# Feed-forward section: addressing of the gate tiles for the GELU, and the GpSimd operation that fills the convolution halo

A Trainium2 kernel in raw Bass, reviewed for correctness before it was run.

## The reference

~~~python
import jax, jax.numpy as jnp
from jax import lax
import numpy as np
D_MODEL = 2048
BATCH = 1
SEQ = 256
DEPTH = 2
CHUNK = 64
N_MEM = 256
HEAD_DIM = 64
A_HEADS = 16
A_LEFT_CHUNKS = 8
A_BAND = (A_LEFT_CHUNKS + 1) * CHUNK
REL_CLIP = 128
B_HEADS = 16
B_KV_HEADS = 2
B_GROUP = B_HEADS // B_KV_HEADS
B_WINDOW = 128
B_LEFT_CHUNKS = B_WINDOW // CHUNK - 1
ROPE_THETA = 10000.0
A_W = A_HEADS * HEAD_DIM
B_QW = B_HEADS * HEAD_DIM
B_KW = B_KV_HEADS * HEAD_DIM
ATT_IN = 3 * A_W + B_QW + 2 * B_KW
ATT_OUT = A_W + B_QW
D_RNN = D_MODEL
RNN_BLOCKS = 16
RNN_BLOCK_W = D_RNN // RNN_BLOCKS
RNN_CONV = 4
LRU_C = 8.0
XA_HEADS = 4
XA_HEAD_DIM = 128
XA_W = XA_HEADS * XA_HEAD_DIM
D_FF = 5632
FFN_CONV = 3
EPS = 1e-6
N_ATT = (DEPTH + 1) // 2
N_REC = DEPTH // 2
kernel_name = "hybrid_chunked_relpos_swa_sink_rglru_convffn"
def rms_norm(x, g):
    xf = x.astype(jnp.float32)
    y = xf * lax.rsqrt(jnp.mean(xf * xf, axis=-1, keepdims=True) + EPS)
    return (y * g.astype(jnp.float32)).astype(x.dtype)
def causal_depthwise_conv(x, w, b):
    K = w.shape[0]
    S = x.shape[1]
    xp = jnp.pad(x, ((0, 0), (K - 1, 0), (0, 0)))
    y = b
    for k in range(K):
        y = y + xp[:, k:k + S] * w[k]
    return y
def rope(x, pos):
    half = x.shape[-1] // 2
    inv = ROPE_THETA ** (-jnp.arange(half, dtype=jnp.float32) / half)
    ang = pos.astype(jnp.float32)[:, None] * inv[None, :]
    cos = jnp.cos(ang)[None, :, None, :]
    sin = jnp.sin(ang)[None, :, None, :]
    xf = x.astype(jnp.float32)
    x1, x2 = xf[..., :half], xf[..., half:]
    return jnp.concatenate([x1 * cos - x2 * sin, x2 * cos + x1 * sin], axis=-1).astype(x.dtype)
def chunk_band(t, n_left):
    S = t.shape[1]
    nc = S // CHUNK
    band = (n_left + 1) * CHUNK
    tp = jnp.pad(t, ((0, 0), (n_left * CHUNK, 0), (0, 0), (0, 0)))
    idx = (jnp.arange(nc) * CHUNK)[:, None] + jnp.arange(band)[None, :]
    return jnp.take(tp, idx, axis=1)
def band_valid(nc, n_left):
    band = (n_left + 1) * CHUNK
    kpos = (jnp.arange(nc) * CHUNK)[:, None] + jnp.arange(band)[None, :] - n_left * CHUNK
    return kpos >= 0
def chunked_relpos_attention(q, k, v, rel_bias):
    B_, S, H, Dh = q.shape
    nc = S // CHUNK
    qc = q.reshape(B_, nc, CHUNK, H, Dh)
    kb = chunk_band(k, A_LEFT_CHUNKS)
    vb = chunk_band(v, A_LEFT_CHUNKS)
    s = jnp.einsum('bcqhd,bckhd->bhcqk', qc, kb).astype(jnp.float32) * (Dh ** -0.5)
    dist = (A_LEFT_CHUNKS * CHUNK + jnp.arange(CHUNK))[:, None] - jnp.arange(A_BAND)[None, :]
    dist = jnp.clip(dist, -REL_CLIP, REL_CLIP) + REL_CLIP
    bias = rel_bias[:, dist].astype(jnp.float32)
    s = s + bias[None, :, None]
    valid = band_valid(nc, A_LEFT_CHUNKS)
    s = jnp.where(valid[None, None, :, None, :], s, -1e30)
    p = jax.nn.softmax(s, axis=-1).astype(v.dtype)
    o = jnp.einsum('bhcqk,bckhd->bcqhd', p, vb)
    return o.reshape(B_, S, H * Dh)
def sliding_window_gqa_sinks(q, k, v, sinks):
    B_, S, H, Dh = q.shape
    nc = S // CHUNK
    qc = q.reshape(B_, nc, CHUNK, B_KV_HEADS, B_GROUP, Dh)
    kb = chunk_band(k, B_LEFT_CHUNKS)
    vb = chunk_band(v, B_LEFT_CHUNKS)
    s = jnp.einsum('bcqkgd,bcjkd->bkgcqj', qc, kb).astype(jnp.float32) * (Dh ** -0.5)
    valid = band_valid(nc, B_LEFT_CHUNKS)
    s = jnp.where(valid[None, None, None, :, None, :], s, -1e30)
    sink = sinks.astype(jnp.float32).reshape(B_KV_HEADS, B_GROUP)[None, :, :, None, None, None]
    sink = jnp.broadcast_to(sink, s.shape[:-1] + (1,))
    p = jax.nn.softmax(jnp.concatenate([s, sink], axis=-1), axis=-1)[..., :-1].astype(v.dtype)
    o = jnp.einsum('bkgcqj,bcjkd->bcqkgd', p, vb)
    return o.reshape(B_, S, H * Dh)
def attention_layer(h, pos, w_in, a_qn, a_kn, a_rel, b_qn, b_kn, b_sinks, w_out):
    B_, S, _ = h.shape
    proj = h @ w_in
    splits = [A_W, 2 * A_W, 3 * A_W, 3 * A_W + B_QW, 3 * A_W + B_QW + B_KW]
    a_q, a_k, a_v, b_q, b_k, b_v = jnp.split(proj, splits, axis=-1)
    a_q = rms_norm(a_q.reshape(B_, S, A_HEADS, HEAD_DIM), a_qn)
    a_k = rms_norm(a_k.reshape(B_, S, A_HEADS, HEAD_DIM), a_kn)
    a_v = a_v.reshape(B_, S, A_HEADS, HEAD_DIM)
    o_a = chunked_relpos_attention(a_q, a_k, a_v, a_rel)
    b_q = rope(rms_norm(b_q.reshape(B_, S, B_HEADS, HEAD_DIM), b_qn), pos)
    b_k = rope(rms_norm(b_k.reshape(B_, S, B_KV_HEADS, HEAD_DIM), b_kn), pos)
    b_v = b_v.reshape(B_, S, B_KV_HEADS, HEAD_DIM)
    o_b = sliding_window_gqa_sinks(b_q, b_k, b_v, b_sinks)
    return jnp.concatenate([o_a, o_b], axis=-1) @ w_out
def block_diag_linear(x, w, b):
    xb = x.reshape(x.shape[:-1] + (RNN_BLOCKS, RNN_BLOCK_W))
    y = jnp.einsum('bsni,nio->bsno', xb, w)
    return y.reshape(x.shape) + b
def rg_lru(x, ga_w, ga_b, gx_w, gx_b, lam):
    r = jax.nn.sigmoid(block_diag_linear(x, ga_w, ga_b).astype(jnp.float32))
    i = jax.nn.sigmoid(block_diag_linear(x, gx_w, gx_b).astype(jnp.float32))
    log_a = -LRU_C * r * jax.nn.softplus(-lam.astype(jnp.float32))
    a = jnp.exp(log_a)
    mult = jnp.sqrt(-jnp.expm1(2.0 * log_a))
    u = mult * i * x.astype(jnp.float32)
    def combine(c1, c2):
        a1, b1 = c1
        a2, b2 = c2
        return a1 * a2, a2 * b1 + b2
    _, hs = lax.associative_scan(combine, (a, u), axis=1)
    return hs.astype(x.dtype)
def rglru_layer(h, w_in, conv_w, conv_b, ga_w, ga_b, gx_w, gx_b, lam, w_out):
    proj = h @ w_in
    gate_br, rec_br = jnp.split(proj, [D_RNN], axis=-1)
    xr = causal_depthwise_conv(rec_br, conv_w, conv_b)
    y = rg_lru(xr, ga_w, ga_b, gx_w, gx_b, lam)
    return (jax.nn.gelu(gate_br) * y) @ w_out
def memory_cross_attention(h, memn, wq, wkv, qn, kn, wo):
    B_, S, _ = h.shape
    M = memn.shape[1]
    q = rms_norm((h @ wq).reshape(B_, S, XA_HEADS, XA_HEAD_DIM), qn)
    k, v = jnp.split(memn @ wkv, [XA_W], axis=-1)
    k = rms_norm(k.reshape(B_, M, XA_HEADS, XA_HEAD_DIM), kn)
    v = v.reshape(B_, M, XA_HEADS, XA_HEAD_DIM)
    s = jnp.einsum('bshd,bmhd->bhsm', q, k).astype(jnp.float32) * (XA_HEAD_DIM ** -0.5)
    p = jax.nn.softmax(s, axis=-1).astype(v.dtype)
    o = jnp.einsum('bhsm,bmhd->bshd', p, v).reshape(B_, S, XA_W)
    return o @ wo
def conv_ffn(h, w_up, conv_w, conv_b, w_down):
    u = causal_depthwise_conv(h @ w_up, conv_w, conv_b)
    val, gate = jnp.split(u, 2, axis=-1)
    return (jax.nn.gelu(gate) * val) @ w_down
def setup_inputs(seed: int = 0) -> dict:
    key = jax.random.key(seed)
    ks = iter(jax.random.split(key, 40))
    def nrm(shape, scale):
        return jax.random.normal(next(ks), shape, jnp.float32) * scale
    def gain(shape):
        return 1.0 + nrm(shape, 0.05)
    inp = {}
    inp["x"] = nrm((BATCH, SEQ, D_MODEL), 1.0)
    inp["mem"] = nrm((BATCH, N_MEM, D_MODEL), 1.0)
    inp["att_norm"] = gain((N_ATT, D_MODEL))
    inp["att_w_in"] = nrm((N_ATT, D_MODEL, ATT_IN), D_MODEL ** -0.5)
    inp["att_a_qnorm"] = gain((N_ATT, HEAD_DIM))
    inp["att_a_knorm"] = gain((N_ATT, HEAD_DIM))
    inp["att_a_relbias"] = nrm((N_ATT, A_HEADS, 2 * REL_CLIP + 1), 0.2)
    inp["att_b_qnorm"] = gain((N_ATT, HEAD_DIM))
    inp["att_b_knorm"] = gain((N_ATT, HEAD_DIM))
    inp["att_b_sinks"] = nrm((N_ATT, B_HEADS), 0.5)
    inp["att_w_out"] = nrm((N_ATT, ATT_OUT, D_MODEL), ATT_OUT ** -0.5)
    inp["rec_norm"] = gain((N_REC, D_MODEL))
    inp["rec_w_in"] = nrm((N_REC, D_MODEL, 2 * D_RNN), D_MODEL ** -0.5)
    inp["rec_conv_w"] = nrm((N_REC, RNN_CONV, D_RNN), RNN_CONV ** -0.5)
    inp["rec_conv_b"] = nrm((N_REC, D_RNN), 0.01)
    inp["rec_gate_a_w"] = nrm((N_REC, RNN_BLOCKS, RNN_BLOCK_W, RNN_BLOCK_W), RNN_BLOCK_W ** -0.5)
    inp["rec_gate_a_b"] = nrm((N_REC, D_RNN), 0.01)
    inp["rec_gate_x_w"] = nrm((N_REC, RNN_BLOCKS, RNN_BLOCK_W, RNN_BLOCK_W), RNN_BLOCK_W ** -0.5)
    inp["rec_gate_x_b"] = nrm((N_REC, D_RNN), 0.01)
    u = jax.random.uniform(next(ks), (N_REC, D_RNN), jnp.float32, 0.9, 0.999)
    a0 = u ** (1.0 / LRU_C)
    inp["rec_lambda"] = jnp.log(a0) - jnp.log1p(-a0)
    inp["rec_w_out"] = nrm((N_REC, D_RNN, D_MODEL), D_RNN ** -0.5)
    inp["mem_norm"] = gain((D_MODEL,))
    inp["xa_norm"] = gain((DEPTH, D_MODEL))
    inp["xa_wq"] = nrm((DEPTH, D_MODEL, XA_W), D_MODEL ** -0.5)
    inp["xa_wkv"] = nrm((DEPTH, D_MODEL, 2 * XA_W), D_MODEL ** -0.5)
    inp["xa_qnorm"] = gain((DEPTH, XA_HEAD_DIM))
    inp["xa_knorm"] = gain((DEPTH, XA_HEAD_DIM))
    inp["xa_wo"] = nrm((DEPTH, XA_W, D_MODEL), XA_W ** -0.5)
    inp["ffn_norm"] = gain((DEPTH, D_MODEL))
    inp["ffn_w_up"] = nrm((DEPTH, D_MODEL, 2 * D_FF), D_MODEL ** -0.5)
    inp["ffn_conv_w"] = nrm((DEPTH, FFN_CONV, 2 * D_FF), FFN_CONV ** -0.5)
    inp["ffn_conv_b"] = nrm((DEPTH, 2 * D_FF), 0.01)
    inp["ffn_w_down"] = nrm((DEPTH, D_FF, D_MODEL), D_FF ** -0.5)
    return inp
def reference(x, mem, att_norm, att_w_in, att_a_qnorm, att_a_knorm, att_a_relbias,
              att_b_qnorm, att_b_knorm, att_b_sinks, att_w_out,
              rec_norm, rec_w_in, rec_conv_w, rec_conv_b, rec_gate_a_w, rec_gate_a_b,
              rec_gate_x_w, rec_gate_x_b, rec_lambda, rec_w_out,
              mem_norm, xa_norm, xa_wq, xa_wkv, xa_qnorm, xa_knorm, xa_wo,
              ffn_norm, ffn_w_up, ffn_conv_w, ffn_conv_b, ffn_w_down):
    pos = jnp.arange(x.shape[1], dtype=jnp.int32)
    memn = rms_norm(mem, mem_norm)
    for layer in range(DEPTH):
        i = layer // 2
        if layer % 2 == 0:
            x = x + attention_layer(rms_norm(x, att_norm[i]), pos, att_w_in[i],
                                    att_a_qnorm[i], att_a_knorm[i], att_a_relbias[i],
                                    att_b_qnorm[i], att_b_knorm[i], att_b_sinks[i], att_w_out[i])
        else:
            x = x + rglru_layer(rms_norm(x, rec_norm[i]), rec_w_in[i], rec_conv_w[i], rec_conv_b[i],
                                rec_gate_a_w[i], rec_gate_a_b[i], rec_gate_x_w[i], rec_gate_x_b[i],
                                rec_lambda[i], rec_w_out[i])
        x = x + memory_cross_attention(rms_norm(x, xa_norm[layer]), memn, xa_wq[layer], xa_wkv[layer],
                                       xa_qnorm[layer], xa_knorm[layer], xa_wo[layer])
        x = x + conv_ffn(rms_norm(x, ffn_norm[layer]), ffn_w_up[layer], ffn_conv_w[layer],
                         ffn_conv_b[layer], ffn_w_down[layer])
    return x
_drawn_inputs = setup_inputs
def setup_inputs(seed=0):
    import zlib
    import numpy as np
    out = dict(_drawn_inputs(seed))
    spreads = {}
    factors = {'att_norm': 3.0,
     'att_a_qnorm': 8.0,
     'att_a_knorm': 7.784,
     'att_b_qnorm': 8.0,
     'att_b_knorm': 8.0,
     'att_b_sinks': 8.0,
     'rec_gate_a_b': 64.0,
     'rec_gate_x_b': 48.557,
     'mem_norm': 4.37,
     'xa_norm': 7.169,
     'xa_qnorm': 7.465,
     'xa_knorm': 7.555,
     'ffn_conv_b': 4.67}
    for name, (base, spread) in spreads.items():
        noise = np.random.default_rng([zlib.crc32(name.encode()), seed]).standard_normal(out[name].shape)
        drawn = base * np.exp(spread * noise) if base else spread * noise
        out[name] = __import__('jax').numpy.asarray(drawn.astype(out[name].dtype))
    for name, factor in factors.items():
        out[name] = (out[name] * factor).astype(out[name].dtype)
    return out
~~~

## The kernel before

This version passed the check below.

Parts that the change does not touch are left out, as marked.

~~~python
import concourse.bass as bass
from concourse import mybir
from contextlib import ExitStack
import numpy as np
P = 128
D_MODEL, SEQ, N_MEM = 2048, 256, 256
KT = D_MODEL // P
TT = SEQ // P
CHUNK, HEAD_DIM = 64, 64
A_HEADS, B_HEADS, B_KV_HEADS, REL_CLIP = 16, 16, 2, 128
XA_HEADS, XA_DIM = 4, 128
XA_W = XA_HEADS * XA_DIM
A_W = A_HEADS * HEAD_DIM
D_FF = 5632
FT = D_FF // P
X_PARTS = (0, 1, 2, 4, 6, 8, 12, 16)
EPS = 1e-6
LRU_C = 8.0
SLOTS = 4
UE = 1024
COLS = 512
NEG = -1e30
SQ = 32
TOK_DOWN = FT // 2
X_TURNS = {1: (0, 0), 2: (0, 1), 9: (1, 0), 10: (1, 1)}
U_FULL = KT // 2
U_BLOCK = KT // 4
U_XA_OUT = XA_HEADS // 4
U_DOWN = FT // 4
N_BLOCKS = D_MODEL // (2 * P)
N_TOK = 8 * U_FULL + U_FULL // 2
N_MEMP = 4 * U_FULL
N_OUT = N_BLOCKS * U_BLOCK
N_XQ, N_XO = 2 * XA_HEADS, N_BLOCKS * U_XA_OUT
N_UP, N_DOWN = FT * U_BLOCK, N_BLOCKS * U_DOWN
N_REC = 16 * U_BLOCK
OUT1_ORDER = [(0, 0), (0, 1), (0, 2), (1, 0), (1, 1), (1, 2), (2, 0), (2, 1), (2, 2), (0, 3), (1, 3), (2, 3)]
WOVEN = [("x", 0), ("x", 1), ("x", 2), ("x", 3), ("x", 4), ("u", 0), ("x", 5), ("u", 1), ("x", 6), ("u", 2), ("x", 7), ("u", 3),
         ("u", 4), ("u", 5), ("u", 6), ("u", 7)]
U_UP = 2 * (KT // 2)
HALO, RUN = 4, 4 + CHUNK
UP_ITER = FT // 4
MOVES = 16 * 16
FIRST_UNITS = [(b, u) for u in range(U_FULL - 2) for b in range(2)] + [(b, u) for b in range(2) for u in (U_FULL - 2, U_FULL - 1)]
FIRST_SQUARES = {1: (0,), 2: (1,), 3: (2, 3), 4: (4,), 5: (5, 6), 6: (7,)}
FIRST_ADDS = {5: ((0, 2, 2),), 7: ((4, 6, 2),), 8: ((0, 4, 2),), 9: ((0, 1, 1),)}
MEM_SUMS = {1: (0,), 2: (1, 2), 3: (3,)}
XO_BANK = (0, 4, 2, 6, 0, 2, 0, 2)
UP_BANK = (4, 6)
XQ_ORDER = [(0, 0), (1, 0), (0, 1), (2, 0), (1, 1), (3, 0), (2, 1), (3, 1)]
class Chain:
    def __init__(self, sem):
        self.sem, self.n, self.i, self.per, self.at = sem, 0, None, 0, 0
    def mark(self, ins):
        ins.then_inc(self.sem, 1)
        self.n += 1
        return self.n
    def need(self, eng, n):
        eng.wait_ge(self.sem, n if self.i is None else n + self.i * self.per)
    def link(self, eng, ins):
        self.need(eng, self.mark(ins))
    def enter(self, i, per):
        self.i, self.per, self.at = i, per, self.n
    def leave(self, times):
        assert self.n - self.at == self.per, (self.n - self.at, self.per)
        self.i, self.n = None, self.at + self.per * times
def trunk(nc, t):
    F, R = mybir.dt.float32, mybir.dt.float32r
    ALU, ACT, X = mybir.AluOpType, mybir.ActivationFunctionType, mybir.AxisListType.X
    ctx = ExitStack()
    with ctx:
        top = [(nc.sbuf_base + 63) // 64 * 64]
        def at(name, offset, shape, dt=F):
            return nc.alloc_sbuf_tensor_at(name, [P] + shape, dt, offset=offset)
        def size(shape):
            n = 4
            for s in shape:
                n *= s
            return (n + 31) // 32 * 32
        def sb(name, shape, dt=F):
            o = top[0]
            top[0] += size(shape)
            return at(name, o, shape, dt)
        def sem(name):
            return ctx.enter_context(nc.semaphore(name))
        XT = top[0]
        xT = sb("xT", [KT, SEQ])
        XG = top[0]
        xg_hl = sb("xg_hl", [KT, 2, SEQ], R)
        xg_hi, xg_lo = xg_hl[:, :, 0, :], xg_hl[:, :, 1, :]
        raw = sb("raw", [SLOTS, UE])
        w_hi = sb("w_hi", [SLOTS, UE], R)
        w_lo = sb("w_lo", [SLOTS, UE], R)
        AR = top[0]
        a_hl = sb("a_hl", [FT, 2, SEQ], R)
        a_hi, a_lo = a_hl[:, :, 0, :], a_hl[:, :, 1, :]
        y_hl = at("y_hl", AR, [FT, 2, SEQ])
        R1 = AR + size([KT, 2, SEQ])
        R2 = R1 + size([FT - KT, SEQ])
        FFN = top[0]
        UT, ZT = FFN, FFN + size([4, 4, RUN])
        u_t = sb("u_t", [4, 4, RUN])
        z_t = sb("z_t", [4, 4, RUN])
        y_up = at("y_up", UT, [TT, COLS])
        kmem = [at("kmem0", FFN, [XA_HEADS, N_MEM]), sb("kmem1", [XA_HEADS, N_MEM])]
        vmem = [at("vmem0", FFN + 4096, [TT, XA_W]), sb("vmem1", [TT, XA_W])]
        kmem_tok = [at("kmem_tok0", FFN, [TT, XA_W]), at("kmem_tok1", FFN + 2 * size([4, 4, RUN]), [TT, XA_W])]
        acc = sb("acc", [SEQ])
        rb = at("rb", top[0], [TT, P])
        sq = sb("sq", [SEQ])
        r_bc = sb("r_bc", [SEQ])
        ident = sb("ident", [P])
        ones = sb("ones", [P])
        gains = sb("gains", [7, KT])
        fconv = sb("fconv", [FT * 2 * 4])
        rconst = sb("rconst", [KT, 8])
        c2 = sb("c2", [KT])
        c8 = sb("c8", [KT])
        hgain = sb("hgain", [6])
        neg_half = sb("neg_half", [16])
        r_tok = sb("r_tok", [8, TT])
        v_tok = sb("v_tok", [TT])
        assert top[0] <= nc.sbuf_usable_end, (top[0], nc.sbuf_usable_end)
        memT = at("memT", FFN, [KT, N_MEM])
        qT = at("qT", R1, [8, SEQ])
        kT = at("kT", R1 + 8192, [8, SEQ])
        bqT = at("bqT", R1 + 16384, [8, SEQ])
        bkT = at("bkT", R1 + 24576, [B_KV_HEADS, SEQ])
        bv = at("bv", R1 + 26624, [TT, P])
        small = R1 + 27648
        ss = at("ss", small, [16])
        rq = at("rq", small + 64, [2, 16])
        neg_max = at("neg_max", small + 192, [2, 8])
        sums = at("sums", small + 256, [2, 8])
        sink_e = at("sink_e", small + 320, [2, 8])
        sinks = at("sinks", small + 384, [4, 8])
        rsum = at("rsum", small + 512, [8])
        lam = at("lam", small + 576, [6, KT])
        v = at("v", R2, [TT, A_W])
        O0 = R2 + 8192
        o_hl = [at("o_hl0", O0, [8, 2, SEQ], R), at("o_hl1", R1, [8, 2, SEQ], R)]
        y_tok = at("y_tok", O0, [2, TT, COLS])
        y_sq = at("y_sq", O0 + 8192, [TT, COLS])
# ... lines 144 to 151 left out
        bv2 = at("bv2", XG + 24576, [TT, B_KV_HEADS, 2, HEAD_DIM])
        bias_at = [at("bias0", FFN + 2 * size([4, 4, RUN]), [3 * COLS]), at("bias1", XG + 12288 + 6144, [3 * COLS])]
        mem_sq = [at("mem_sq0", FFN + 4096, [TT, XA_W]), vmem[1]]
        xq = at("xq", R1, [XA_HEADS, SEQ])
# ... lines 156 to 158 left out
        xs = at("xs", R1 + 24576, [8, XA_HEADS, TT])
        x_sq = {name: at("x_sq_down0", FFN, [4, SEQ]) if name == "down0" else at(f"x_sq_{name}", AR + 16384 if name == "out0" else R2 + 20480, [4, SEQ])
                for name in ("out0", "xo0", "down0", "out1", "xo1")}
        c_buf = at("c_buf", R1, [4, SEQ + 3])
# ... lines 163 to 170 left out
        gate_w = at("gate_w", R2 + 12288, [2, 4, P])
        x_turned = at("x_turned", AR + size([FT - 9, 2, SEQ]), [4, TT, KT, SQ])
        x_tok = at("x_tok", XT, [4, TT, COLS])
        cross = at("cross", AR + size([FT - 1, 2, SEQ]), [2, SEQ])
        ps = ctx.enter_context(nc.psum_tensor("ps", [P, 8, COLS], F))
        raw_full = [sem(f"raw_full{s}") for s in range(SLOTS)]
# ... lines 177 to 197 left out
        xpT_done, xo_ps, xo_hi, xo_lo = sem("xpT_done"), sem("xo_ps"), sem("xo_hi"), sem("xo_lo")
        up_out, zt_ready, ut_in, halo_done = sem("up_out"), sem("zt_ready"), sem("ut_in"), sem("halo_done")
        tap_done, mid_done, conv_done, gelu_done = sem("tap_done"), sem("mid_done"), sem("conv_done"), sem("gelu_done")
        g_ready, g_hi, g_lo = sem("g_ready"), sem("g_hi"), sem("g_lo")
# ... lines 202 to 218 left out
        N_UNITS = c
# ... lines 220 to 227 left out
        GAIN = {MEM: 0, ATT: 1, REC: 2, XA0: 3, XA1: 4, FFN0: 5, FFN1: 6}
        XG_BEFORE = {ATT: 0, XA0: KT, FFN0: 2 * KT, REC: 3 * KT, XA1: 4 * KT, FFN1: 5 * KT}
        TOK = ["aq", "aq", "ak", "ak", "bkv", "bq", "bq", "av", "av"]
        TOK_FIRST = [U_FULL * b for b in range(5)] + [U_FULL * b + U_FULL // 2 for b in range(4, 8)]
        TOK_LAST = [f - 1 for f in TOK_FIRST[1:]] + [N_TOK - 1]
        TOK_LAST[0] = FIRST_UNITS.index((0, U_FULL - 1))
        TOK_UNITS = FIRST_UNITS + [(b, u) for b in range(2, len(TOK)) for u in range(TOK_LAST[b] - TOK_FIRST[b] + 1)]
        NEW_TILES = {FIRST_UNITS.index((0, u)): (2 * u, 2 * u + 1) for u in range(U_FULL)}
        NORMED = [b for b, kind in enumerate(TOK) if kind != "av"]
        EVAC = TOK_LAST
        TURN = [EVAC[b] + (4 if kind[0] == "a" else 6) + (b == 1) for b, kind in enumerate(TOK)]
        MEM_SPLIT = 3 * U_FULL
        STATS_AT = {ATT: U_FULL + 3, MEM: 5 * U_FULL}
        MEM_BLOCKS = ["k0", "v0", "k1", "v1"]
        BEFORE = [0, 1, 2, 3]
        BETWEEN = []
        for n in (4, 4, 4, 4, 4, 3, 3, 2):
            f = (BETWEEN[-1][2] or BETWEEN[-1][1])[-1] + 1 if BETWEEN else 4
            BETWEEN.append([[f], [f + 1], list(range(f + 2, f + n))])
        MEM_EVAC = {1: 0, 3: 1, 5: 2}
        KEYS_TURNED = {1: 0, 6: 1}
# ... lines 249 to 251 left out
        def times(k, i, per):
            return k if i is None else k + i * per
        def split_hi(act, c, i=None, per=0):
            s = c % SLOTS
# ... lines 256 to 336 left out
        def stats_pe(pe, n):
            pe.wait_ge(acc_ready, n + 1)
            for tt in range(TT):
                last = nc.tensor.matmul(stat_cols(n)[:, tt:tt + 1], acc[:, tt * P:(tt + 1) * P], ones[:, 0:1],
                                        start=True, stop=True)
            last.then_inc(ssq_ps, 1)
# ... lines 343 to 347 left out
        BC = [REC]
# ... lines 349 to 351 left out
        def rows_dve(dve, n):
# ... lines 353 to 356 left out
            for tt in range(TT):
                last = nc.vector.tensor_scalar(rb[:, tt, :], ones[:, :], r_tok[:, n, tt:tt + 1], None, ALU.mult)
            last.then_inc(rb_ready, 1)
        def bcast_pe(pe, n):
# ... lines 361 to 375 left out
        FIRST_TABLES = [(ident[:, :], "ident"), (hgain[:, :], "hgain")]
        TABLES = [(rope_t[:, :, :, :], "rope_t"), (rope_g, "rope_g"),
                  (mask[:, :], "mask"), (sinks[:, :, :], "sinks"), (rconst[:, :, :], "rconst"), (fconv[:, :], "fconv0")]
        SQ_BEFORE = {"out0": 0, "xo0": N_BLOCKS, "down0": 2 * N_BLOCKS, "out1": 3 * N_BLOCKS, "xo1": 4 * N_BLOCKS}
        block = ctx.enter_context(nc.Block())
        @block.sync
        def _(sp):
            def unit(s, c):
                sp.dma_start(raw[:, s, :], t["w_stream"][c, :, :] if isinstance(c, int) else
                             t["w_stream"][bass.ds(c, 1), :, :].rearrange("a p n -> (a p) n")).then_inc(raw_full[s], 16)
            def x_part(j):
                k0, k1 = X_PARTS[j], X_PARTS[j + 1]
                sp.dma_start(xT[:, k0:k1, :], t["x_t"][:, k0:k1, :]).then_inc(x_in[j], 16)
            def tables(some):
                for dst, name in some:
                    sp.dma_start(dst, t[name]).then_inc(table_in if some is TABLES else ident_in, 16)
            half = UE // 2
            sp.dma_start(raw[:, 0, 0:half], t["w_stream"][0, :, 0:half]).then_inc(half_in, 16)
# ... lines 394 to 416 left out
            def up_units(l, i0, i1):
                c0 = first[f"up{l}"] + 2 * SLOTS
                with sp.Fori(i0, i1) as i:
                    for u in range(U_UP):
                        sp.wait_ge(lo_done, i * U_UP + (c0 + u - SLOTS + 1))
                        sp.dma_start(raw[:, u % SLOTS, :], t["w_stream"][bass.ds(i * U_UP + (c0 + u), 1), :, :].rearrange("a p n -> (a p) n")
                                     ).then_inc(raw_full[u % SLOTS], 16)
                        if u % 8 == 7:
                            sp.wait_ge(zt_ready, i * (2 * TT) + (2 * l * UP_ITER + u // 8 + 1) * TT)
                            for b in range(4):
                                for a in range(4):
                                    sp.dma_start(u_t[SQ * b:SQ * b + SQ, a, :, :].rearrange("p k n -> p (k n)"),
                                                 z_t[SQ * a:SQ * a + SQ, b, :, :].rearrange("p k n -> p (k n)")).then_inc(ut_in, 16)
            units(4 * SLOTS, first["up0"] + 2 * SLOTS)
# ... lines 431 to 448 left out
        def tiles_at(buf, first_tile, n, i=None, per=0):
            if i is None:
                return flat(buf[:, first_tile:first_tile + n, :])
            return flat(buf[:, bass.ds(i * per + first_tile, n), :])
        def pair_tiles(buf, first_tile, n, i=None, per=0):
            if i is None or isinstance(i, int):
                first_tile = times(first_tile, i, per)
# ... lines 456 to 470 left out
        XA_NORM = (XA0, XA1)
        AFTER = {"out0": XA0, "xo0": FFN0, "down0": REC, "out1": XA1, "xo1": FFN1}
        UNITS = {"out0": U_BLOCK, "out1": U_BLOCK, "xo0": U_XA_OUT, "xo1": U_XA_OUT, "down0": U_DOWN}
        GATES_AT = 4
        LAST_STEPS = {0: (8,), 1: (9, 10), 2: (11,), 3: (12,), 4: (13,)}
# ... lines 476 to 487 left out
        def _(pe):
# ... lines 489 to 623 left out
            def attention_out():
                name, c0 = "out0", first["out0"]
                with pe.Fori(0, 2) as i:
                    for q in range(4):
                        pe.wait_ge(proj_free, times(fblock[name] + q + 1, i, 4))
                        for u in range(U_BLOCK):
                            pair_unit(pe, c0 + q * U_BLOCK + u, 4 * (u % 2), o_hl[u // 2], 2 * (q % 2), u == 0, u == U_BLOCK - 1,
                                      i, 4 * U_BLOCK, lambda k, u=u: k % 2 or pe.wait_ge(o_done, 4 * (u // 2) + k // 2 + 1))
            def cross_attention(l):
                n, c0 = XA_NORM[l], first[f"xq{l}"]
# ... lines 634 to 703 left out
            def up_section(l):
                c0 = first[f"up{l}"]
                def body(i):
                    for half in range(1 if i is None else 0, 2):
                        if i is None:
                            pe.wait_ge(proj_free, fblock[f"xo{l}"] + 2 + 3 + 1)
                        else:
                            pe.wait_ge(up_out, times(TT * (2 * l * UP_ITER + half - 1), i, 2 * TT))
                        for u in range(8):
                            token_unit(pe, c0 + 8 * half + u, 2 * u, 2, xg_hi, xg_lo, UP_BANK[half], u == 0, u == 7, None, None, i, U_UP)
                body(None)
                with pe.Fori(1, UP_ITER) as i:
                    body(i)
            def last_section():
                c0 = first["down1"]
                def value_there(k):
                    if k % 4 == 0:
                        pe.wait_ge(g_lo, UP_ITER + k // 4 + 1)
                for n in range(4):
                    if n < 2:
# ... lines 724 to 783 left out
        def _(act):
            ch = chains["act"]
            A = nc.scalar.activation
# ... lines 787 to 798 left out
            act.wait_ge(ones_ready, 1)
            A(r_bc[:, 0:1], ones[:, 0:1], ACT.Copy)
            act.wait_ge(gains_in, 16)
            x_tile(0)
# ... lines 803 to 922 left out
            def out_section(name):
                units, c0, n = UNITS[name], first[name], AFTER[name]
                def body(i, c0, b0):
                    for pos in range(4 * units):
# ... lines 927 to 931 left out
                        if name == "down0" and b0 == 0 and pos < 8:
                            value_slot(0, UP_ITER, pos)
                        if q is not None:
                            act.wait_ge(xsq_used, times(SQ_BEFORE[name] + b0 + q, i, 4))
                            act.wait_ge(proj_free, times(fblock[name] + b0 + q + 3, i, 4))
                            for m in range(2):
                                k = 2 * (b0 + q) + m
                                dst = xg_hi[:, k, :] if i is None else flat(xg_hi[:, bass.ds(i * 8 + k, 1), :])
                                src = xT[:, k, :] if i is None else flat(xT[:, bass.ds(i * 8 + k, 1), :])
                                A(dst, src, ACT.Copy, scale=column(gains_flat, GAIN[n] * KT + k, i, 8)).then_inc(xg_h, 1)
                            part = 2 * (q % 2)
# ... lines 943 to 977 left out
                outputs(0)
                queries(3, c0 + N_XQ - 1)
                transposed(1)
                exps(2)
                outputs(1)
                exps(3)
                transposed(2)
                transposed(3)
                outputs(2)
                outputs(3)
                for u in (N_XQ - 2, N_XQ - 1):
                    split_hi(act, c0 + u + SLOTS)
                woven(l)
            def woven(l):
                c0, n, name = first[f"xo{l}"], (FFN0, FFN1)[l], f"xo{l}"
                for pos, (kind, j) in enumerate(WOVEN):
                    split_hi(act, c0 + pos + SLOTS)
                    if kind == "x":
                        act.wait_ge(xsq_used, SQ_BEFORE[name] + j)
                        act.wait_ge(proj_free, fblock[name] + j + 3)
                        for k in (2 * j, 2 * j + 1):
                            A(by_tile_order(xg_hi[:, k, :]), by_chunk(xT[:, k, :]), ACT.Copy, scale=gains[:, GAIN[n], k:k + 1]).then_inc(xg_h, 1)
                        part = 2 * (j % 2)
                        A(flat(x_sq[name][:, part:part + 2, :]), flat(xT[:, 2 * j:2 * j + 2, :]), ACT.Square).then_inc(xsq_ready, 1)
                    elif j == 7:
                        if l:
                            act.wait_ge(fconv_in, 16)
                        act.wait_ge(rtok_ready, n + 1)
                        up_tiles(l, None, 0)
            def up_tiles(l, i, half):
                b = 2 * l * UP_ITER + half
                act.wait_ge(pe_unit, times(first[f"up{l}"] + 8 * (half + 1), i, U_UP))
                if i is not None or b:
                    act.wait_ge(conv_done, times(4 * b, i, 8))
                for tt in range(TT):
                    A(y_up[:, tt, :], ps[:, UP_BANK[half] + tt, :], ACT.Copy, scale=r_tok[:, (FFN0, FFN1)[l], tt:tt + 1]).then_inc(up_out, 1)
            def taps(l, i, back, half, tiles):
                b = 2 * (l * UP_ITER - back) + half
                act.wait_ge(ut_in, times(MOVES * (b + 1), i, 2 * MOVES))
                for m in tiles:
                    w = 4 * (4 * (1 - half) + m) - 32 * back
                    A(chunks(y_tile(half, m - 4 * back, i)), u_t[:, :, m, HALO:RUN], ACT.Identity, scale=column(fconv, w + 2, i, 32),
                      bias=column(fconv, w + 3, i, 32)).then_inc(tap_done, 1)
            def gate_gelu(l, i):
                act.wait_ge(conv_done, times(8 * l * UP_ITER + 4, i, 8))
                x = pair_tiles(y_hl[:, :, 0, :], 0, 4, i, 4)
                A(x, x, ACT.Gelu_apprx_tanh).then_inc(gelu_done, 1)
            def value_hi(l, i, back):
                act.wait_ge(g_ready, times(l * UP_ITER - back + 1, i, 1))
                A(pair_tiles(a_hi, -4 * back, 4, i, 4), pair_tiles(y_hl[:, :, 1, :], -4 * back, 4, i, 4), ACT.Copy).then_inc(g_hi, 1)
            def value_slot(l, i, u):
                if u in (3, 4):
                    taps(l, i, 1, 1, (2 * u - 6, 2 * u - 5))
                if u == 6:
                    value_hi(l, i, 1)
            def up_section(l):
                c0 = first[f"up{l}"]
                def body(i):
                    for u in range(8 if i is None else 0, U_UP):
                        split_hi(act, c0 + u + SLOTS, i, U_UP)
                        if u % 8 == 7:
                            up_tiles(l, i, u // 8)
                        if u < 8:
                            value_slot(l, i, u)
                        if u in (11, 12):
                            taps(l, i, 0, 0, (2 * u - 22, 2 * u - 21))
                        if u == 13:
                            gate_gelu(l, i)
                body(None)
                body(1)
                if l:
                    act.wait_ge(x_tok_in, MOVES)
                with act.Fori(2, UP_ITER) as i:
                    body(i)
            def cross_part(c, block, bank, i):
                act.wait_ge(pe_unit, times(c + 1, i, 4 * U_BLOCK))
                act.wait_ge(proj_free, times(block + 2, i, 4))
                A(cross[:, :, :], ps[:, bank:bank + 2, SEQ:2 * SEQ], ACT.Copy).then_inc(cross_ready, 1)
            def rec_step(i, u):
                if u in (0, 4, 8) or (u == 12 and not isinstance(i, int)):
                    q = u // U_BLOCK + 1
                    cross_part(first["rec"] + U_FULL + u - 1, fblock["rec"] + q, 2 * (q % 2), i)
                if u == 0:
                    act.wait_ge(c_scaled, times(1, i, 1))
                    if i is not None:
                        act.wait_ge(ix_ready, i)
                        act.wait_ge(gates_ps, i)
                    for m in range(4):
                        A(xr[:, m, :], c_buf[:, m, 3:3 + SEQ], ACT.Identity, scale=column(rconst_flat, 8 * m + 3, i, 32),
                          bias=column(rconst_flat, 8 * m + 4, i, 32)).then_inc(rtap_done, 1)
                if u == GATES_AT + 1:
                    act.wait_ge(gates_ps, times(1, i, 1))
                    if i is not None:
                        act.wait_ge(h_ready, i)
                    for m in range(4):
# ... lines 1073 to 1090 left out
                if u == 13:
                    act.wait_ge(ry_ready, times(1, i, 1))
                    A(pair_tiles(a_hi, 0, 4, i, 4), u_rec[:, :, :], ACT.Copy).then_inc(ry_hi, 1)
            def rec_section():
                c0 = first["rec"]
# ... lines 1096 to 1119 left out
            for c in range(first["down1"], N_UNITS - SLOTS):
                split_hi(act, c + SLOTS)
                if c < first["down1"] + 8:
                    value_slot(1, UP_ITER, c - first["down1"])
        @block.vector
        def _(dve):
            ch = chains["dve"]
            V = nc.vector
# ... lines 1128 to 1139 left out
            V.memset(neg_half[:, :], -0.5)
            V.memset(ones[:, :], 1.0).then_inc(ones_ready, 1)
            dve.wait_ge(gains_in, 16)
            for c in range(SLOTS):
# ... lines 1144 to 1311 left out
            def out_section(name):
                units, c0, n = UNITS[name], first[name], AFTER[name]
                def body(i, c0, b0):
                    if i is not None:
                        ch.enter(i, 4)
                    for pos in range(4 * units):
# ... lines 1318 to 1321 left out
                        down_value = name == "down0" and b0 == 0 and pos < 8
                        if q is not None:
                            dve.wait_ge(pe_unit, times(c + 1, i, 4 * units))
                            x = tiles_at(xT, 2 * (b0 + q), 2, i, 8).rearrange("p (a n) -> p a n", a=2)
# ... lines 1326 to 1329 left out
                        if down_value:
                            value_slot(0, UP_ITER, pos)
                        if q is not None:
                            dve.wait_ge(proj_free, times(fblock[name] + b0 + q + 3, i, 4))
                            for m in range(2):
                                k = 2 * (b0 + q) + m
                                dve.wait_ge(xg_h, times(XG_BEFORE[n] + k + 1, i, 8))
                                if i is None:
                                    dst, src, hi = xg_lo[:, k, :], xT[:, k, :], xg_hi[:, k, :]
                                else:
                                    dst, src, hi = (flat(z[:, bass.ds(i * 8 + k, 1), :]) for z in (xg_lo, xT, xg_hi))
                                low(dst, src, column(gains_flat, GAIN[n] * KT + k, i, 8), hi, xg_l)
                    if i is not None:
                        ch.leave(2)
                if name in ("out1", "down0"):
# ... lines 1345 to 1401 left out
            def woven(l):
                c0, n, name = first[f"xo{l}"], (FFN0, FFN1)[l], f"xo{l}"
                if l == 0:
                    V.memset(z_t[:, :, :, 0:HALO], 0.0)
                for pos, (kind, j) in enumerate(WOVEN):
                    if kind == "x":
# ... lines 1408 to 1421 left out
            def up_turn(l, i, half):
                b = 2 * l * UP_ITER + half
                if i is not None or b:
                    dve.wait_ge(ut_in, times(MOVES * b, i, 2 * MOVES))
                for tt in range(TT):
                    dve.wait_ge(up_out, times(TT * b + tt + 1, i, 2 * TT))
                    V.transpose(z_t[:, :, :, HALO:RUN].rearrange("p b k (i t) -> p t (b k) i", t=TT)[:, tt, :, :],
                                y_up[:, tt, :].rearrange("p (c j) -> p c j", j=SQ)).then_inc(zt_ready, 1)
            def conv(l, i, back, half, tiles):
                b = 2 * (l * UP_ITER - back) + half
                if tiles[0] == 0:
                    dve.wait_ge(halo_done, times(b + 1, i, 2))
                for j, count in ((1, mid_done), (0, conv_done)):
                    for m in tiles:
                        dve.wait_ge(tap_done if j else mid_done, times(4 * b + m + 1, i, 8))
                        y = chunks(y_tile(half, m - 4 * back, i))
                        V.scalar_tensor_tensor(y, u_t[:, :, m, HALO - 2 + j:RUN - 2 + j], column(fconv, 4 * (4 * (1 - half) + m) - 32 * back + j, i, 32),
                                               y, ALU.mult, ALU.add).then_inc(count, 1)
            def product(l, i, back):
                b = l * UP_ITER - back
                dve.wait_ge(conv_done, times(8 * b + 8, i, 8))
                dve.wait_ge(gelu_done, times(b + 1, i, 1))
                gate, value = (pair_tiles(y_hl[:, :, half, :], -4 * back, 4, i, 4) for half in range(2))
                V.tensor_tensor(value, value, gate, ALU.mult).then_inc(g_ready, 1)
            def value_lo(l, i, back):
                dve.wait_ge(g_hi, times(l * UP_ITER - back + 1, i, 1))
                V.tensor_tensor(pair_tiles(a_lo, -4 * back, 4, i, 4), pair_tiles(y_hl[:, :, 1, :], -4 * back, 4, i, 4),
                                pair_tiles(a_hi, -4 * back, 4, i, 4).bitcast(F), ALU.subtract).then_inc(g_lo, 1)
            def value_slot(l, i, u):
                if u in (3, 4):
# ... lines 1452 to 1456 left out
            def up_section(l):
                c0 = first[f"up{l}"]
                def body(i, turns={}):
                    for u in range(8 if i is None else 0, U_UP):
                        split_lo(dve, c0 + u + SLOTS, i, U_UP)
                        if u in turns:
# ... lines 1463 to 1473 left out
                if l:
                    dve.wait_ge(x_tok_in, MOVES)
                with dve.Fori(2, UP_ITER) as i:
                    body(i)
            def x_turn(tt, half):
# ... lines 1479 to 1481 left out
            def last_section():
                c0 = first["down1"]
                for c in range(c0, N_UNITS):
# ... lines 1485 to 1492 left out
                    if c < c0 + 8:
                        value_slot(1, UP_ITER, u)
                for tt in range(TT):
                    dve.wait_ge(tile_ps, tt + 1)
                    x = x_tok[:, 3, tt, :]
                    V.tensor_tensor(x, x, ps[:, 2 + tt, :], ALU.add).then_inc(tile_done, 1)
            def rec_block(i, q):
                dve.wait_ge(cross_ready, times(cblock["rec"] + q + 1, i, 4))
                if q in (2, 3) and i is not None:
                    dve.wait_ge(ry_ready, i)
                part = 2 * (q % 2)
# ... lines 1504 to 1518 left out
            def rec_scan(i, u):
                a, s, x = flat(a_rec[:, :, :]), flat(sqrt_t[:, :, :]), flat(u_rec[:, :, :])
                if u == 9:
                    dve.wait_ge(a_ready, times(4, i, 4))
                    dve.wait_ge(sqrt_ready, times(1, i, 1))
                    if i is not None:
                        dve.wait_ge(ry_lo, i)
                    V.scalar_tensor_tensor(x, a, 1.0, s, ALU.add, ALU.mult).then_inc(m_ready, 1)
# ... lines 1527 to 1539 left out
                if u == 13:
                    dve.wait_ge(ry_hi, times(1, i, 1))
                    V.tensor_tensor(pair_tiles(a_lo, 0, 4, i, 4), u_rec[:, :, :], pair_tiles(a_hi, 0, 4, i, 4).bitcast(F),
                                    ALU.subtract).then_inc(ry_lo, 1)
            def rec_work(i, u):
                if u in (0, 4, 8) or (u == 12 and not isinstance(i, int)):
                    rec_block(i, u // U_BLOCK + 1)
                if u in (0, 1, 2):
# ... lines 1548 to 1582 left out
        def _(pool):
            ch = chains["pool"]
            G = nc.gpsimd
# ... lines 1586 to 1613 left out
                if nb == 1:
                    mem_part(1)
                if nb == 2:
                    mem_part(2)
                    mem_part(3)
                for j in MEM_SUMS.get(nb, ()):
                    pool.wait_ge(mem_in[j], 16)
                    sum_squares(pool, memT, range(4 * j, 4 * j + 4))
                if nb == 3:
                    G.engine_nop().then_inc(acc_ready, 1)
                if nb == 4:
                    stats_pool(pool, MEM)
                    load_bias(0)
            load_bias(1)
            load_bias(2)
            pow_head(len(NORMED), TT * XA_HEADS)
            load_bias(3)
            pow_head(len(NORMED) + 1, TT * XA_HEADS)
            def out_section(name):
                n = AFTER[name]
                pool.wait_ge(ssq_ps, n)
                ch.link(pool, G.memset(acc[:, :], 0.0))
                with pool.Fori(0, N_BLOCKS // 2) as i:
                    ch.enter(i, 2)
                    for q in range(2):
                        pool.wait_ge(xsq_ready, times(SQ_BEFORE[name] + q + 1, i, 2))
                        pool.wait_ge(xsq_used, times(SQ_BEFORE[name] + q + 1, i, 2))
                        total, squares = acc[:, :], [x_sq[name][:, 2 * q + m, :] for m in range(2)]
                        if n in (FFN0, FFN1):
                            total, squares = by_tile_order(total), [by_chunk(x) for x in squares]
                        ch.link(pool, G.tensor_tensor(total, total, squares[0], ALU.add))
                        G.tensor_tensor(total, total, squares[1], ALU.add).then_inc(xsq_used, 1)
                    ch.leave(N_BLOCKS // 2)
                pool.wait_ge(xsq_used, SQ_BEFORE[name] + N_BLOCKS + 1)
                G.engine_nop().then_inc(acc_ready, 1)
                if n not in XA_NORM:
                    stats_pool(pool, n)
            def cross_attention(l):
                stats_pool(pool, XA_NORM[l])
                for h in range(XA_HEADS):
                    pool.wait_ge(xvar_ready, 4 * l + h + 1)
                    G.tensor_tensor(xs[:, 2, h, :], xs[:, 1, h, :], neg_half[:, 0:TT], ALU.pow).then_inc(xrq_ready, 1)
            def halos(l):
                def halo(i, half):
                    pool.wait_ge(ut_in, times(MOVES * (2 * l * UP_ITER + half + 1), i, 2 * MOVES))
                    G.tensor_copy(u_t[:, 1:4, :, HALO - 2:HALO], u_t[:, 0:3, :, RUN - 2:RUN]).then_inc(halo_done, 1)
                with pool.Fori(0, UP_ITER) as i:
                    for half in range(2):
                        halo(i, half)
            def gate_load(i):
                src = t["gate_w"][:, 0, :, :, :] if i is None else t["gate_w"][:, bass.ds(i, 1), :, :, :].rearrange("p q w m n -> p (q w) m n")
                pool.dma_start(gate_w[:, :, :, :], src).then_inc(gate_w_in, 16)
            def gate_inputs(i):
                pool.wait_ge(i_ready, times(4, i, 4))
                G.tensor_tensor(flat(i_gate[:, :, :]), flat(i_gate[:, :, :]), flat(xr[:, :, :]), ALU.mult).then_inc(ix_ready, 1)
            out_section("out0")
            cross_attention(0)
            out_section("xo0")
            halos(0)
            pool.wait_ge(g_lo, UP_ITER)
            pool.dma_start(fconv[:, :], t["fconv1"]).then_inc(fconv_in, 16)
            out_section("down0")
            pool.wait_ge(pe_unit, first["rec"])
            gate_load(None)
            gate_inputs(None)
            with pool.Fori(1, 4) as i:
                pool.wait_ge(gates_ps, i)
                gate_load(i)
                gate_inputs(i)
            out_section("out1")
            cross_attention(1)
            out_section("xo1")
            halos(1)
def _stream(inp):
    def blocks(w, nk, n):
        k, cols = w.shape
        return w.reshape(k // (nk * P), nk, P, cols // n, n).transpose(3, 0, 2, 1, 4).reshape(-1, P, nk * n)
    def in_runs(w):
        return w.reshape(w.shape[0], -1, 4, 4, SQ).transpose(0, 1, 3, 2, 4).reshape(w.shape[0], -1)
    def by_squares(w):
        return w.reshape(-1, KT, 4, SQ).transpose(0, 2, 1, 3).reshape(-1, D_MODEL)
    def pairs(w, n, swap=False):
        k, cols = w.shape
        w = w.reshape(k, 2, cols // 2 // n, n)
        if swap:
            w = w[:, ::-1]
        return w.transpose(0, 2, 1, 3).reshape(k, cols)
    a = {k: np.asarray(v) for k, v in inp.items()}
    w_in = a["att_w_in"][0]
    qk = blocks(w_in[:, :2 * A_W], 2, COLS)
    parts = [qk[[U_FULL * b + u for b, u in FIRST_UNITS]], qk[len(FIRST_UNITS):], blocks(w_in[:, 4 * A_W:], 4, 2 * P),
# ... lines 1705 to 1762 left out
def kernel(**inputs):
# ... lines 1764 to 1767 left out
    t = {k: nc.dram_tensor(f"in_{k}", v.shape, mybir.dt.from_np(v.dtype), kind="ExternalInput").ap() for k, v in arrays.items()}
    t["out_t"] = nc.dram_tensor("out_t", (4, TT, P, COLS), mybir.dt.float32, kind="ExternalOutput").ap()
# ... lines 1770 to 1775 left out
~~~

## The change

The change gives the feed-forward buffer a second view, `y_iter`, split by loop trip. The gate GELU can then select its four tiles with the loop variable itself instead of a scaled tile index. The two-column halo that each 64-token run takes from the run before it is now produced by a GpSimd multiply by a block of ones instead of a copy. Results, buffers and semaphore counts are meant to stay as they were.

~~~diff
--- before.py
+++ after.py
@@ -94,8 +94,9 @@
         AR = top[0]
         a_hl = sb("a_hl", [FT, 2, SEQ], R)
         a_hi, a_lo = a_hl[:, :, 0, :], a_hl[:, :, 1, :]
         y_hl = at("y_hl", AR, [FT, 2, SEQ])
+        y_iter = at("y_iter", AR, [UP_ITER, 4, 2, SEQ])
         R1 = AR + size([KT, 2, SEQ])
         R2 = R1 + size([FT - KT, SEQ])
         FFN = top[0]
         UT, ZT = FFN, FFN + size([4, 4, RUN])
@@ -1019,9 +1020,9 @@
                     A(chunks(y_tile(half, m - 4 * back, i)), u_t[:, :, m, HALO:RUN], ACT.Identity, scale=column(fconv, w + 2, i, 32),
                       bias=column(fconv, w + 3, i, 32)).then_inc(tap_done, 1)
             def gate_gelu(l, i):
                 act.wait_ge(conv_done, times(8 * l * UP_ITER + 4, i, 8))
-                x = pair_tiles(y_hl[:, :, 0, :], 0, 4, i, 4)
+                x = y_iter[:, i or 0, :, 0, :] if i is None or isinstance(i, int) else y_iter[:, bass.ds(i, 1), :, 0, :].rearrange("p a k n -> p (a k) n")
                 A(x, x, ACT.Gelu_apprx_tanh).then_inc(gelu_done, 1)
             def value_hi(l, i, back):
                 act.wait_ge(g_ready, times(l * UP_ITER - back + 1, i, 1))
                 A(pair_tiles(a_hi, -4 * back, 4, i, 4), pair_tiles(y_hl[:, :, 1, :], -4 * back, 4, i, 4), ACT.Copy).then_inc(g_hi, 1)
@@ -1655,9 +1656,10 @@
                     G.tensor_tensor(xs[:, 2, h, :], xs[:, 1, h, :], neg_half[:, 0:TT], ALU.pow).then_inc(xrq_ready, 1)
             def halos(l):
                 def halo(i, half):
                     pool.wait_ge(ut_in, times(MOVES * (2 * l * UP_ITER + half + 1), i, 2 * MOVES))
-                    G.tensor_copy(u_t[:, 1:4, :, HALO - 2:HALO], u_t[:, 0:3, :, RUN - 2:RUN]).then_inc(halo_done, 1)
+                    one = ones[:, 0:24].rearrange("p (a k n) -> p a k n", a=3, k=4)
+                    G.tensor_tensor(u_t[:, 1:4, :, HALO - 2:HALO], u_t[:, 0:3, :, RUN - 2:RUN], one, ALU.mult).then_inc(halo_done, 1)
                 with pool.Fori(0, UP_ITER) as i:
                     for half in range(2):
                         halo(i, half)
             def gate_load(i):
~~~

## The check

The check is the build for the chip, then a run in the instruction-level simulator with its race detector on. The run must end, and the outputs must be finite and agree with the reference within bounds. The ways it can end:

A. it passes
B. a data race: two accesses to the same memory (SBUF, PSUM or DRAM) that nothing orders, a PSUM bank conflict among them
C. a semaphore race: a wait that different increments can meet, or an increment or clear that is not ordered with a wait and can change what the wait sees
D. deadlock or hang: instructions wait on each other for ever, whether the build finds the cycle, the simulator stops, or the run times out
E. NaN or inf turns up in an output or on the way
F. wrong values: finite, but they differ from the reference by more than the check allows
G. a read of memory that was never written or still holds another tile's data, or an access out of bounds
H. the build refuses the kernel: no space, an operand or instruction that the hardware rules do not allow, or a check of the builder such as low-precision accumulation
I. the chip stops the program with an error

## The review, before the run

**The new view.** `y_hl` is `[FT, 2, SEQ]` and `y_iter` is `[UP_ITER, 4, 2, SEQ]`, both fp32 at offset `AR`. `FT` is 44 and `UP_ITER` is 11, so both hold 22528 elements per partition and `y_iter` stays inside `a_hl`.
- Tile 4i+k of `y_hl`, half 0, starts at (4i+k)·512. `y_iter[:, i, k, 0, :]` starts at i·2048 + k·512, which is the same address.
- `i or 0` gives 0 for `body(None)` and 1 for `body(1)`, as `pair_tiles(..., 0, 4, i, 4)` did.
- In `Fori(2, UP_ITER)`, `bass.ds(i, 1)` runs from 2 to 10 in a dimension of 11. The merge `(a k)` is legal: `a` has count 1, and its step of 2048 is four times the step of `k`. The result is `[P, 4, 256]` in every case.

**Ordering of the GELU.** It reads and writes the same elements in place, as before. It waits on `conv_done` at 8·(11l+i)+4, so the four gate tiles of this trip are convolved. `product` waits on `gelu_done`. `value_hi` overwrites the gate half as `a_hi` only after `g_ready`. The new handle changes no address, and aliasing by fixed offset is already the kernel's practice (`a_hl`, `y_hl`).

**Halo shapes.** Source and destination are `u_t[:, 0:3, :, 66:68]` and `u_t[:, 1:4, :, 2:4]`, both `[128, 3, 4, 2]`. `ones[:, 0:24]` split with a=3, k=4 gives n=2, the same shape. That makes three free dimensions. The Trainium skill's page on DVE scalar operands calls the tensor-tensor layout three 3-D patterns, so this fits. The outer two also merge, since 272 = 4·68. All operands start at partition 0 and are fp32 in SBUF. GpSimd already runs `G.tensor_tensor` with `ALU.mult` in `gate_inputs`.

**Overlap inside `u_t`.** Reads fall on columns 66 and 67 of each 68-column run and writes on columns 2 and 3. The address ranges interleave, but no element is both read and written. The copy had the same pattern.

**The new read, `ones`.** This deserves the least trust, because GpSimd now reads a buffer that DVE wrote and the diff adds no wait.
- The memset of `ones` precedes every `V.transpose` in DVE order. The chain is transpose, `zt_ready`, `sp.wait_ge(zt_ready, ...)`, the sixteen moves, then `pool.wait_ge(ut_in, ...)` in `halo` itself.
- That orders the memset before the multiply. The kernel already relies on a later DVE completion to cover earlier DVE writes: `neg_half` is memset with no increment of its own, and GpSimd reads it for `pow`.
- No visible line writes `ones` again. `rb` is 1024 bytes at the start of `sq`, which is also 1024 bytes, so it ends before `r_bc` and `ident`. `memT` ends at FFN+16384, below `acc` at FFN+16896. PE and DVE only read `ones`.

**Reuse of `u_t`.** `y_up` lies on top of it. `up_tiles` waits for `conv_done` at 4·b, and that convolution waited for `halo_done`, so the GpSimd reads are finished before ACT writes. The taps read columns 4 to 67 only, so they do not meet the halo write.

**Counts.** There is still one `halo_done` per half: 22 per layer and 44 in all. The largest wait in `conv` is 2·21+1+1 = 44. `ut_in` rises by 16·16 = 256 per half and its waits are untouched. No increment moved, so no new cycle or ambiguous wait appears.

**Numerics and initialisation.** An fp32 product with 1.0 is exact for finite values. Columns 66 and 67 have been filled by the moves that `ut_in` reports, so no unwritten byte is read.

**What remains.** A builder rule could object to the interleaved in-place ranges of a two-input operation, or to a handle reached only by an in-place instruction. Nothing shown supports either.

Chances: A 0.92, B 0.02, C 0.005, D 0.01, E 0.005, F 0.01, G 0.01, H 0.015, I 0.005.

Forecast: A

## The result

The version read memory that it had not written, or went out of bounds.

~~~text
RuntimeError: Attempt to read data for sbuf tensor y_iter_56 (id: 13) accessed memory that's potentially conflicting with
  - y_hl_55 (line 74, 
~~~

## The repair

A later version passed the same check. Against the failing version:

~~~diff
--- before.py
+++ after.py
@@ -88,20 +88,20 @@
         XG = top[0]
         xg_hl = sb("xg_hl", [KT, 2, SEQ], R)
         xg_hi, xg_lo = xg_hl[:, :, 0, :], xg_hl[:, :, 1, :]
         raw = sb("raw", [SLOTS, UE])
         w_hi = sb("w_hi", [SLOTS, UE], R)
         w_lo = sb("w_lo", [SLOTS, UE], R)
         AR = top[0]
         a_hl = sb("a_hl", [FT, 2, SEQ], R)
         a_hi, a_lo = a_hl[:, :, 0, :], a_hl[:, :, 1, :]
-        y_hl = at("y_hl", AR, [FT, 2, SEQ])
         y_iter = at("y_iter", AR, [UP_ITER, 4, 2, SEQ])
+        y_hl = y_iter[:, :, :, :, :].rearrange("p i k h n -> p (i k) h n")
         R1 = AR + size([KT, 2, SEQ])
         R2 = R1 + size([FT - KT, SEQ])
         FFN = top[0]
         UT, ZT = FFN, FFN + size([4, 4, RUN])
         u_t = sb("u_t", [4, 4, RUN])
         z_t = sb("z_t", [4, 4, RUN])
         y_up = at("y_up", UT, [TT, COLS])
         kmem = [at("kmem0", FFN, [XA_HEADS, N_MEM]), sb("kmem1", [XA_HEADS, N_MEM])]
         vmem = [at("vmem0", FFN + 4096, [TT, XA_W]), sb("vmem1", [TT, XA_W])]
~~~

## Why

**The fault.** The change allocates a second tensor over bytes that already had one:

`y_hl = at("y_hl", AR, [FT, 2, SEQ])`
`y_iter = at("y_iter", AR, [UP_ITER, 4, 2, SEQ])`

Both calls go through `at`, which ends in `nc.alloc_sbuf_tensor_at(...)`, so these are two separate allocations at one offset. Counting back from the repair's hunk header, that return statement is line 74. This is the line the message gives beside `y_hl_55`.

The layouts agree element by element. Tile 4i+k, half 0, starts at element (4i+k)·512 in one and i·2048 + k·512 in the other. What differs is the allocation under which the bytes were written. The simulator refuses a read like the GELU's of bytes that still belong to another allocation.

**Order of events.** The diff names `y_iter` in two places only, its allocation and `gate_gelu`. Every other producer and consumer is unchanged and cannot know the new name.

1. The taps on ACT write the gate tiles through `y_tile(half, ...)`. `conv` on DVE updates them in place through the same helper. The body of `y_tile` is left out, but it predates `y_iter`, and the message names `y_hl` as the holder.
2. `gate_gelu` waits on `conv_done`, then runs `A(x, x, ACT.Gelu_apprx_tanh)` with `x` taken from `y_iter`. The instruction reads `x` before it writes it. Nothing has ever been written through `y_iter`.
3. The read finds bytes that belong to `y_hl`, and the run stops: "Attempt to read data for sbuf tensor y_iter_56 (id: 13) accessed memory that's potentially conflicting with - y_hl_55".

In ACT's program order the first such read is the one in `body(None)` of `up_section(0)`, at `u == 13`. The message does not state the trip.

A second crossing lies behind the first. `product` reads the gate through `pair_tiles(y_hl[:, :, half, :], ...)` after the GELU would have written it through `y_iter`. By the same rule that read should be refused too (not run).

**Why the older alias passed.** `a_hl` and `y_hl` also share `AR`. There, `value_hi` and `value_lo` read `y_hl` and write `a_hi` and `a_lo`. Data crosses from one name to the other only through an instruction that reads the first and writes the second. In the shown feed-forward code, each name reads what was written through it.

**The repair.** Two lines matter. The separate allocation of `y_hl` is removed, and this takes its place:

`y_hl = y_iter[:, :, :, :, :].rearrange("p i k h n -> p (i k) h n")`

One allocation remains, and `y_hl` becomes a view of it. The merge of `i` and `k` is exact, because the step of `i` (2048) is four steps of `k` (512). The taps, `conv`, the GELU and `product` now reach the gate and value tiles under one tensor, and `value_hi` and `value_lo` read the value tiles under it; they still write through `a_hl`.

This cures the cause the checker named, which was two owners for one set of live values. It moves no data and changes no address, wait or increment. The waits on `conv_done` and `gelu_done` already ordered the accesses.

**What is unrelated.** The repair keeps the GELU's `y_iter` indexing and the GpSimd multiply by `one` in `halo`, and that version passes. Neither is at fault.

**Not settled.** The message is cut off after the first conflicting name, so any further names are unknown. No run tested the opposite crossing in `product` alone.

## On a chip

Only the checker objects, as far as the code shows: both names give the same addresses, and the semaphores already order the writers before the GELU. The Trainium skill's page "SBUF — State Buffer" describes an operand as a start address with steps and counts, so an instruction carries no allocation name. The failing version was not run on a chip.

## The review in hindsight

The step that went wrong is: "The new handle changes no address, and aliasing by fixed offset is already the kernel's practice (`a_hl`, `y_hl`)." It was assumed that the new alias is used as the old one is. It is not: the shown feed-forward code writes `a_hl` before reading it, taking its data from `y_hl` by an explicit instruction, while `y_iter` is meant to see values that `y_hl` holds.

The diff and the unchanged code printed with it show this. `y_iter` appears in its allocation and in `gate_gelu`, and there the first act of `A(x, x, ...)` is a read. No writer through `y_iter` exists before it, and `product` then reads the result back through `y_hl`.

The review came near in its last doubt, "a handle reached only by an in-place instruction", but closed it with "Nothing shown supports either" and gave G 0.01. Its initialisation check covered the halo columns and did not ask under which tensor the gate tiles had been written. It called the read of `ones` the least trusted place. That part was sound: the repaired version keeps the multiply and passes.

The address arithmetic, the counts and the ordering in the review stand.

## What to carry to other kernels

When a change adds a second allocation at an existing offset, list for each name who writes through it and who reads through it. A read like the GELU's through one name of values last written through the other is refused by the simulator, even where addresses and waits are right. To get another shape on live data, allocate once and derive the second shape with `rearrange`. An existing overlap of two allocations is a precedent for a new one only if the new alias is written and read as the old one is.
